# A change to a kernel

A Trainium2 kernel in Tile for eight cores. Each change is traced through the code before it is run; then its result is given, and at the end why.

## The inputs

From the reference program:

~~~python
D_MODEL = 1024
BATCH = 1
SEQ = 2048
DEPTH = 1
D_MIX = 2 * D_MODEL
D_ATT = D_MIX // 2
ATT_HEAD_DIM = 64
ATT_HEADS = D_ATT // ATT_HEAD_DIM
ATT_STEPS = 128
DILATIONS = (1, 4, 16)
D_SSM = D_MIX - D_ATT
SSM_HEAD_DIM = 64
SSM_HEADS = D_SSM // SSM_HEAD_DIM
SSM_GROUPS = 2
SSM_STATE = 128
CONV_WIDTH = 4
CHUNK = 128
D_CONV = D_SSM + 2 * SSM_GROUPS * SSM_STATE
D_IN_PROJ = 4 * D_ATT + D_SSM + D_CONV + SSM_HEADS
SPLITS = (D_ATT, 2 * D_ATT, 3 * D_ATT, 4 * D_ATT, 4 * D_ATT + D_SSM, 4 * D_ATT + D_SSM + D_CONV)
NORM_EPS = 1e-5
kernel_name = 'hybrid_dilated_attn_ssd_block'
_drawn_inputs = setup_float32
def setup_float32(seed: int = 0) -> dict:
    key = jax.random.key(0)
    ks = jax.random.split(key, 14)
    beta = (8.0 * DEPTH) ** -0.25
    f32 = jnp.float32
    x = jax.random.normal(ks[0], (BATCH, SEQ, D_MODEL), f32)
    col_scale = np.ones((D_IN_PROJ,), np.float32)
    col_scale[2 * D_ATT:3 * D_ATT] = beta
    col_scale[4 * D_ATT + D_SSM:4 * D_ATT + 2 * D_SSM] = beta
    w_in = jax.random.normal(ks[1], (DEPTH, D_MODEL, D_IN_PROJ), f32) * (D_MODEL ** -0.5) * jnp.asarray(col_scale)
    conv_w = jax.random.normal(ks[2], (DEPTH, CONV_WIDTH, D_CONV), f32) * (CONV_WIDTH ** -0.5)
    conv_b = 0.02 * jax.random.normal(ks[3], (DEPTH, D_CONV), f32)
    dt0 = jnp.exp(jax.random.uniform(ks[4], (DEPTH, SSM_HEADS), f32, math.log(1e-3), math.log(1e-1)))
    dt_bias = dt0 + jnp.log(-jnp.expm1(-dt0))
    a_log = jnp.log(jax.random.uniform(ks[5], (DEPTH, SSM_HEADS), f32, 1.0, 16.0))
    d_skip = 1.0 + 0.1 * jax.random.normal(ks[6], (DEPTH, SSM_HEADS), f32)
    att_norm_g = 1.0 + 0.1 * jax.random.normal(ks[7], (DEPTH, D_ATT), f32)
    ssm_norm_g = 1.0 + 0.1 * jax.random.normal(ks[8], (DEPTH, D_SSM), f32)
    w_out = jax.random.normal(ks[9], (DEPTH, D_MIX, D_MODEL), f32) * (D_MIX ** -0.5) * beta
    ln_g = 1.0 + 0.1 * jax.random.normal(ks[10], (DEPTH, D_MODEL), f32)
    ln_b = 0.02 * jax.random.normal(ks[11], (DEPTH, D_MODEL), f32)
    return {'x': x, 'w_in': w_in, 'conv_w': conv_w, 'conv_b': conv_b, 'dt_bias': dt_bias,
            'a_log': a_log, 'd_skip': d_skip, 'att_norm_g': att_norm_g, 'ssm_norm_g': ssm_norm_g,
            'w_out': w_out, 'ln_g': ln_g, 'ln_b': ln_b}
def setup_float32(seed=0):
    import zlib
    import numpy as np
    out = dict(_drawn_inputs(seed))
    spreads = {}
    factors = {'conv_b': 3.806, 'ln_b': 2.849, 'd_skip': 2.683}
    for name, (base, spread) in spreads.items():
        noise = np.random.default_rng([zlib.crc32(name.encode()), seed]).standard_normal(out[name].shape)
        drawn = base * np.exp(spread * noise) if base else spread * noise
        out[name] = __import__('jax').numpy.asarray(drawn.astype(out[name].dtype))
    for name, factor in factors.items():
        out[name] = (out[name] * factor).astype(out[name].dtype)
    return out
def setup_inputs():
    return {k: jnp.asarray(v).astype(jnp.bfloat16) for k, v in setup_float32(0).items()}
~~~

## The kernel

This version passes the check below. Parts that the changes do not touch are left out, as marked.

~~~python
import numpy as np
import ml_dtypes
import concourse.bass as bass
from concourse import mybir
from concourse.libnrt import ArmIdentity, get_dma_mask_from_physical
BF = mybir.dt.bfloat16
F32 = mybir.dt.float32
ACTF = mybir.ActivationFunctionType
OP = mybir.AluOpType
DIL = (1, 4, 16)
ALPHA = 2.0 ** 0.25
EPS = 1e-5
NPBF = ml_dtypes.bfloat16
GS = {1: 32, 4: 10, 16: 4}
NG = {1: 4, 4: 13, 16: 32}
G0 = {1: 13, 4: 17, 16: 30}
def input_shard_spec():
    return {}
def _split3(v):
    v = np.asarray(v, np.float32)
    hi = v.astype(NPBF).astype(np.float32)
    mid = (v - hi).astype(NPBF).astype(np.float32)
    lo = (v - hi - mid).astype(NPBF).astype(np.float32)
    return hi, mid, lo
def _tables():
    p = np.arange(128)
    ident = np.eye(128)
    tri = (p[:, None] <= p[None, :]).astype(np.float32)
    ones = np.ones((128, 128))
# ... lines 30 to 45 left out
    for H in range(2):
# ... lines 47 to 71 left out
def kernel(tc, ins, outs):
    nc = tc.nc
    x, w_in, w_out, out = ins["x"], ins["w_in"], ins["w_out"], outs[0]
# ... lines 75 to 81 left out
    pid = nc.partition_id()
    GROUPS = [list(range(8))]
    by_logical = {ArmIdentity(i, n=128).logical: ArmIdentity(i, n=128) for i in range(128)}
    from contextlib import ExitStack
    with ExitStack() as st:
        cp = st.enter_context(tc.sbuf_pool(name="cp", bufs=1))
        ps = st.enter_context(tc.psum_pool(name="ps", bufs=6))
        pj = st.enter_context(tc.psum_pool(name="pj", bufs=2))
        wk = st.enter_context(tc.sbuf_pool(name="wk", bufs=2))
        early = ExitStack()
        ep = early.enter_context(tc.sbuf_pool(name="ep", bufs=1))
        def bank(dt=F32, shape=(128, 512)):
            return ps.tile(list(shape), dt, tag="ps", name="psb")
        def pbank():
            return pj.tile([128, 512], F32, tag="pj", name="pjb")
        HS = (slice(0, 64), slice(64, 128))
        S512 = lambda c: slice(c * 512, (c + 1) * 512)
        wo = cp.tile([128, 16, 1024], BF, name="wo")
        xT = [wo[:, 4 * c:4 * c + 4, :].rearrange("p a (b f) -> p (a b) f", b=2) for c in range(4)]
        offs = {"q": pid * 128, "k": pid * 128 + 1024, "v": pid * 128 + 2048,
                "xs": pid * 128 + 5120, "za": pid * 128 + 3072, "zs": pid * 128 + 4096}
        wt = {n: ep.tile([128, 8, 128], BF, name=f"w_{n}") for n in offs}
        wbc = ep.tile([128, 8, 66], BF, name="wbc")
        def load_w(n, eng=None):
            (eng or nc.scalar).dma_start(out=wt[n][:], in_=w_in[0, :, bass.ds(offs[n], 128)].rearrange("(k p) c -> p k c", p=128))
        def load_x(c, eng=None, k0=0, k1=8):
            (eng or nc.sync).dma_start_transpose(out=xT[c][:, k0:k1, :], in_=x[0, c * 512:(c + 1) * 512, k0 * 128:k1 * 128])
        load_x(0)
        load_w("q")
        load_w("k")
        load_x(1)
        bcoff = (pid & 4) * 32 + (pid & 1) * 64 + (pid & 2) * 128
        nc.scalar.dma_start(out=wbc[:, :, 0:64], in_=w_in[0, :, bass.ds(bcoff + 6144, 64)].rearrange("(k p) c -> p k c", p=128))
        nc.scalar.dma_start(out=wbc[:, :, 64:66], in_=w_in[0, :, bass.ds(pid * 2 + 6656, 2)].rearrange("(k p) c -> p k c", p=128))
        zero = ep.tile([128, 512], BF, name="zero")
        nc.vector.memset(zero[:], 0.0)
        def warm(n, src):
            p = bank()
            for _ in range(n):
                nc.tensor.matmul(p[:], src[:, 0:128], src[:], start=True, stop=True)
        warm(25, zero)
        base = ep.tile([128, 448], F32, name="base")
        sm = cp.tile([128, 3, 2], BF, name="sm")
        for i, n in enumerate(("dt_bias", "a_log", "d_skip")):
            nc.gpsimd.dma_start(out=sm[:, i, :], in_=ins[n][0:1, bass.ds(pid * 2, 2)].to_broadcast([128, 2]))
        scol = cp.tile([128, 6], F32, name="scol")
        nc.gpsimd.dma_start(out=scol[:], in_=t_scol[bass.ds(pid, 1), :, :].rearrange("a p f -> p (a f)"))
        nc.gpsimd.dma_start(out=base[:], in_=t_base[:])
        consts = cp.tile([128, 512], BF, name="consts")
        nc.gpsimd.dma_start(out=consts[:], in_=t_const[:])
        ident, tri, gmask, ones = (consts[:, i * 128:(i + 1) * 128] for i in range(4))
        load_w("v"); load_w("xs", nc.sync)
        prm = cp.tile([32, 128], BF, name="prm")
        nc.vector.memset(prm[:], 0.0)
        prmb = ep.tile([1, 2, 128], BF, name="prmb")
        cw, cb = ins["conv_w"], ins["conv_b"]
        def load_prm():
            for i, (o, n, at) in enumerate(((pid * 128, 128, 0), (bcoff + 1024, 64, 0), (bcoff + 1024, 64, 64))):
                row = 0 if i == 0 else 4
                nc.gpsimd.dma_start(out=prm[row:row + 4, at:at + n], in_=cw[0, :, bass.ds(o, n)])
                nc.gpsimd.dma_start(out=prmb[:, row // 4, at:at + n], in_=cb[:, bass.ds(o, n)])
            nc.gpsimd.dma_start(out=prm[10:18, :], in_=ins["att_norm_g"].rearrange("o (k p) -> (o k) p", p=128))
            nc.gpsimd.dma_start(out=prm[18:26, :], in_=ins["ssm_norm_g"].rearrange("o (k p) -> (o k) p", p=128))
        augL = cp.tile([128, 5, 128], BF, name="augL")
        AUG = cp.tile([128, 2048], BF, name="AUG")
        def late_loads():
            load_x(2); load_x(3)
            load_w("za", nc.sync); load_w("zs", nc.sync)
            nc.sync.dma_start(out=augL[:], in_=t_aug[bass.ds(pid, 1), :, :].rearrange("a p (v f) -> p (a v) f", v=5))
            nc.sync.dma_start(out=AUG[0:64, :], in_=t_pat[:])
            nc.sync.dma_start(out=AUG[64:128, :], in_=t_pat[:])
        late_loads()
        MK = {0: (0, 256), 1: (256, 512), (2, 0): (512, 576), (2, 1): (576, 704)}
        masks = ep.tile([128, 2, 704], F32, name="masks")
        for di, (a, b, o) in enumerate(((0, 256, 0), (0, 256, 256), (256, 448, 512))):
            for hh in range(2):
                nc.vector.tensor_scalar(masks[:, hh, o:o + b - a], base[:, a:b], scol[:, hh * 3 + di:hh * 3 + di + 1], None, OP.mult)
        load_prm()
        Vd = [cp.tile([128, 16, 3, 64], BF, name=f"V{d}") for d in DIL]
        for t in Vd:
            nc.gpsimd.memset(t[:, :, 1:2, :], 1.0)
        prmT = cp.tile([128, 32], F32, name="prmT")
        dg = ep.tile([128, 8, 128], BF, name="dg")
        dcol = cp.tile([128, 1], F32, name="dcol")
        acol = cp.tile([128, 2], F32, name="acol")
        bl2 = cp.tile([128, 8], F32, name="bl2")
# ... lines 168 to 171 left out
        def params():
            pp = bank(BF, (128, 32))
            nc.tensor.transpose(pp[:], prm[:], ident[0:32, 0:32])
            nc.vector.tensor_copy(prmT[:], pp[:])
            for k in (4, 5, 6, 7, 0, 1, 2, 3):
                nc.vector.tensor_scalar(dg[:, k, :], ident, prmT[:, k:k + 1], None, OP.mult)
        def params2():
            nc.vector.tensor_scalar(dcol[0:64], sm[0:64, 2, 0:1], 0.5, None, OP.mult)
            nc.vector.tensor_scalar(dcol[64:128], sm[64:128, 2, 1:2], 0.5, None, OP.mult)
            nc.scalar.activation(acol[:], sm[:, 1, :], ACTF.Exp)
            nc.vector.tensor_scalar(acol[:], acol[:], -1.0, None, OP.mult)
        def proj(n, c):
            p = pbank()
            w = wt[n]
            for k in range(8):
                nc.tensor.matmul(p[:], w[:, k, :], xT[c][:, k, :], start=(k == 0), stop=(k == 7))
            return p
        qT = cp.tile([128, 2048], BF, name="qT")
        kT = cp.tile([128, 2048], BF, name="kT")
        vT = ep.tile([128, 2048], BF, name="vT")
        m = [cp.tile([128, 16, 2], BF, name=f"m{d}") for d in DIL]
        qk16 = cp.tile([128, 2, 16, 128], BF, name="qk16")
        q16, k16 = qk16[:, 0, :, :], qk16[:, 1, :, :]
        q4 = lambda t, n, r: t[:, n * 512 + r: (n + 1) * 512: 4]
        def ttr(dst, src, msk):
            jk = ep.tile([128, 256], BF, tag="junk", name="junk", bufs=2)
            n = src.shape[-1]
            nc.vector.tensor_tensor_reduce(jk[:, 0:n], src, msk, 1.0, -3e38, OP.add, OP.max, dst)
        def q_proj(c):
            p = proj("q", c)
            nc.scalar.mul(qT[:, S512(c)], p[:], 0.125)
            nc.gpsimd.tensor_copy(q16[:, :, c * 32:(c + 1) * 32], qT[:, S512(c)].rearrange("p (j r) -> p r j", r=16))
        def k_proj(c):
            p = proj("k", c)
            nc.scalar.copy(kT[:, S512(c)], p[:])
            nc.gpsimd.tensor_copy(k16[:, :, c * 32:(c + 1) * 32], kT[:, S512(c)].rearrange("p (j r) -> p r j", r=16))
        def v_proj(c):
            p = proj("v", c)
            nc.scalar.copy(vT[:, S512(c)], p[:])
        def pass1_d1(c, half):
            if True:
                S = [bank(), bank()]
# ... lines 214 to 224 left out
        def pass1_d4(c, half):
            if True:
                S = [bank(), bank()]
# ... lines 228 to 238 left out
        def pass1_d16(H, gs):
# ... lines 240 to 242 left out
            for g in gs:
                S = [bank(), bank()]
# ... lines 245 to 253 left out
        def vprep(di, n):
            p = bank(BF, (128, 4, 128))
            for i in range(4):
                if di == 0:
                    src = vT[:, (4 * n + i) * 128:(4 * n + i + 1) * 128]
                elif di == 1:
                    src = q4(vT, n, i)
                nc.tensor.transpose(p[:, i, :], src, ident[:])
            nc.scalar.copy(Vd[di][:, 4 * n:4 * n + 4, 0::2, :], p[:].rearrange("p t (h e) -> p t h e", h=2))
        def vprep16(H, g):
            p = bank(BF, (128, 4, 128))
            for i in range(4):
                r = 4 * g + i
                nc.tensor.transpose(p[64 * H:64 * H + 64, i, :], vT[:, 1024 * H + r:1024 * (H + 1):16], ident[:])
            nc.scalar.copy(Vd[2][64 * H:64 * H + 64, 4 * g:4 * g + 4, 0::2, :], p[64 * H:64 * H + 64].rearrange("p t (h e) -> p t h e", h=2))
        raw = ep.tile([128, 2051], BF, name="rawxs")
        nc.gpsimd.memset(raw[:, 0:3], 0.0)
        rbc = [ep.tile([128, 515], BF, name=f"rbc{H}") for H in range(2)]
        nc.gpsimd.memset(rbc[0][0:64, 0:3], 0.0)
        dtr = ep.tile([66, 2, 2048], BF, name="dtr")
        xsT = cp.tile([128, 2048], BF, name="xsT")
        BT = cp.tile([128, 2048], BF, name="BT")
        CT = cp.tile([128, 2048], BF, name="CT")
        bcx = [nc.dram_tensor(f"bcx{H}", [1024, 512], BF) for H in range(2)]
        zT = {n: cp.tile([128, 2048], BF, name=f"z{n}") for n in ("za", "zs")}
        def bcdt(c):
            p = pbank()
            for k in range(8):
                nc.tensor.matmul(p[0:66, :], wbc[:, k, :], xT[c][:, k, :], start=(k == 0), stop=(k == 7))
            H, lo = c // 2, 64 * (c % 2)
            nc.scalar.copy(rbc[H][lo:lo + 64, 3:515], p[0:64, :])
            if c < 3:
                n = c + 1
                nc.scalar.copy(rbc[n // 2][64 * (n % 2):64 * (n % 2) + 64, 0:3], p[0:64, 509:512])
            dr = slice(64, 66)
            nc.scalar.copy(dtr[dr, 0, S512(c)], p[dr, :])
            nc.vector.tensor_tensor(dtr[dr, 1, S512(c)], p[dr, :], dtr[dr, 0, S512(c)], OP.subtract)
        def conv(src, o, wrow, brow, dst):
            a = bank()
            for k in range(4):
                nc.tensor.matmul(a[:], dg[:, wrow + k, :], src[:, o + k:o + k + 512], start=(k == 0), stop=False)
            nc.tensor.matmul(a[:], prmb[:, brow - 8, :], ones[0:1, 0:1].to_broadcast([1, 512]), start=False, stop=True)
            t = wk.tile([128, 512], BF, tag="tanh", name="tanh")
            nc.scalar.activation(t[:], a[:], ACTF.Tanh, scale=0.5)
            nc.vector.scalar_tensor_tensor(dst, t[:], 1.0, a[:], OP.add, OP.mult)
        def exchange(H):
            sb = wk.tile([128, 512], BF, tag="sbc", name="sbc")
            conv(rbc[H], 0, 4, 9, sb[:])
            with tc.collective(replica_groups=GROUPS, shared_outs=[bcx[H][:]], sems=1) as cc:
                (recv,) = cc.sems
                cc.remote_dma_broadcast_einops(bcx[H][:], sb[:], remote_sem=recv, repeat="R p f -> S (R p) f")
                cc.wait_inc(recv, 16, acquire=[bcx[H][:]])
            for t, T in enumerate((BT, CT)):
                for i in range(2):
                    nc.gpsimd.dma_start(out=T[64 * i:64 * i + 64, H * 1024:(H + 1) * 1024].rearrange("p (t f) -> p t f", t=2),
                                      in_=bcx[H][bass.ds((pid & 4) * 128 + (2 * t + i) * 128, 128), :].rearrange("(t p) f -> p t f", t=2))
        def xs_proj(c):
            p = proj("xs", c)
            nc.scalar.copy(raw[:, 3 + c * 512:3 + (c + 1) * 512], p[:])
            conv(raw, c * 512, 0, 8, xsT[:, S512(c)])
        def gate(n, c):
            p = proj(n, c)
            t = wk.tile([128, 512], BF, tag="tanh", name="tanh")
            nc.scalar.activation(t[:], p[:], ACTF.Tanh, scale=0.5)
            nc.vector.scalar_tensor_tensor(zT[n][:, S512(c)], t[:], 1.0, p[:], OP.add, OP.mult)
        sv = {}
        cl = lambda n, d=F32: cp.tile([128, 32], d, name=n)
        c3 = lambda t: t.rearrange("p (c h) -> p c h", h=2)
        def dt_a():
            pd = bank(F32, (128, 32))
            for i in range(16):
                for j in range(2):
                    nc.tensor.matmul(pd[:, 2 * i:2 * i + 2], dtr[64:66, j, i * 128:(i + 1) * 128], ident[64:66, 64:66], start=(j == 0), stop=(j == 1))
            d0 = cl("d0")
            nc.vector.tensor_tensor(c3(d0[:]), c3(pd[:]), sm[:, 0:1, :].to_broadcast([128, 16, 2]), OP.add)
            ab = cl("ab")
            nc.scalar.activation(ab[:], d0[:], ACTF.Abs)
            nc.scalar.activation(ab[:], ab[:], ACTF.Exp, scale=-1.0)
            nc.scalar.activation(ab[:], ab[:], ACTF.Ln, bias=1.0)
            dt = cl("dt")
            nc.vector.scalar_tensor_tensor(dt[:], d0[:], 0.0, ab[:], OP.max, OP.add)
            hdt = cl("hdt")
            nc.vector.tensor_scalar(hdt[:], dt[:], 0.5, None, OP.mult)
            adt = cl("adt")
            nc.vector.tensor_tensor(c3(adt[:]), c3(dt[:]), acol[:].unsqueeze(1).to_broadcast([128, 16, 2]), OP.mult)
            ahi, alo = cl("ahi", BF), cl("alo", BF)
            nc.vector.tensor_copy(ahi[:], adt[:])
            nc.vector.tensor_tensor(alo[:], adt[:], ahi[:], OP.subtract)
            sv.update(hdt=hdt, ahi=ahi, alo=alo)
# ... lines 343 to 357 left out
        def mrep(c):
            H, jo = c // 2, (c % 2) * 32
            R = [bank() for _ in range(3)]
# ... lines 361 to 369 left out
            t = wk.tile([128, 2, 512], BF, tag="mr", name="mr")
# ... lines 371 to 376 left out
        def pt_tiles(c, v):
            i0 = 1 if (v == 1 and c == 0) else 0
            res = []
            S = [bank(), bank()]
            for hh in range(2):
# ... lines 382 to 384 left out
                else:
                    rhs = AUG[h, S512(c)].rearrange("p (j r) -> p r j", r=4)
                nc.tensor.matmul(S[hh][:, i0 * 128:], augL[h, v, :], rhs, start=True, stop=False, skip_group_check=True)
            for i in range(i0, 4):
                for hh in range(2):
                    h = HS[hh]
                    if v < 2:
                        kb = 4 * c + i - v
                        l, r = kT[h, kb * 128:(kb + 1) * 128], qT[h, (4 * c + i) * 128:(4 * c + i + 1) * 128]
                    else:
                        l, r = q4(kT, c - (v - 2), i)[h], q4(qT, c, i)[h]
                    nc.tensor.matmul(S[hh][:, i * 128:(i + 1) * 128], l, r, start=False, stop=(i == 3), skip_group_check=True)
            for hh in range(2):
                P = wk.tile([128, 4, 128], BF, tag="P", name="P", bufs=8)
                pf = P[:].rearrange("p t q -> p (t q)")
                nc.scalar.activation(pf[:, i0 * 128:], S[hh][:, i0 * 128:], ACTF.Exp)
                sgn = 1 if v % 2 == 0 else -1
                nc.gpsimd.affine_select(P[:, i0:, :], P[:, i0:, :], [[0, 4 - i0], [sgn, 128]], OP.is_ge, 0.0, base=0, channel_multiplier=-sgn)
                res.append(P)
            return res
        def pt16(H):
            nk = 64 * (H + 1)
            res = []
            for g in range(2):
                S = [bank(), bank()]
# ... lines 410 to 419 left out
                for hh in range(2):
                    P = wk.tile([128, 8, 64], BF, tag="P16", name="P16", bufs=4)
# ... lines 422 to 426 left out
        at = {}
        def att_p(c, v):
            at.setdefault(c, {})[v] = pt_tiles(c, v)
        def att_p16(H):
            at[("p16", H)] = pt16(H)
        def att_pv(c):
            H = c // 2
            nk = 64 * (H + 1)
            tiles, P16 = at[c], at[("p16", H)]
            O = [bank(), bank()]
            vsl = lambda di, t, hh: Vd[di][:, t, hh:hh + 2, :]
            for hh in range(2):
                first = True
                for i in range(4):
                    nc.tensor.matmul(O[hh][:, i * 128:(i + 1) * 128], vsl(0, 4 * c + i, hh), tiles[0][hh][:, i, :], start=first, stop=False, skip_group_check=True)
                    first = False
                for i in range(4):
                    if 4 * c + i > 0:
                        nc.tensor.matmul(O[hh][:, i * 128:(i + 1) * 128], vsl(0, 4 * c + i - 1, hh), tiles[1][hh][:, i, :], start=False, stop=False, skip_group_check=True)
                for i in range(4):
                    nc.tensor.matmul(O[hh][:, i::4], vsl(1, 4 * c + i, hh), tiles[2][hh][:, i, :], start=False, stop=False, skip_group_check=True)
                    if c > 0:
                        nc.tensor.matmul(O[hh][:, i::4], vsl(1, 4 * c - 4 + i, hh), tiles[3][hh][:, i, :], start=False, stop=False, skip_group_check=True)
                for r in range(16):
                    P = P16[(r // 8) * 2 + hh]
                    jo = (c % 2) * 32
                    nc.tensor.matmul(O[hh][:, r::16], Vd[2][0:nk, r, hh:hh + 2, :], P[0:nk, r % 8, jo:jo + 32],
                                     start=False, stop=(r == 15), skip_group_check=True)
            Lr = wk.tile([1, 2, 512], BF, tag="Lr", name="Lr", bufs=2)
            nc.scalar.copy(Lr[:, 0, :], O[0][64:65, :])
            nc.scalar.copy(Lr[:, 1, :], O[1][0:1, :])
            tiles["O"], tiles["L"] = O, Lr
        def att_l(c):
            Lr = at[c]["L"]
            pl = bank(F32, (128, 8))
            for hh in range(2):
                for i in range(4):
                    nc.tensor.matmul(pl[:, hh * 4 + i:hh * 4 + i + 1], Lr[:, hh, i * 128:(i + 1) * 128], ones[0:1, 0:1], start=True, stop=True)
            rc = wk.tile([128, 8], F32, tag="rc", name="rc")
            nc.vector.reciprocal(rc[:], pl[:])
            rcb = wk.tile([128, 8], BF, tag="rcb", name="rcb")
            nc.vector.tensor_copy(rcb[:], rc[:])
            at[c]["rcb"] = rcb
        def att_o(c):
            O, rcb = at[c]["O"], at[c]["rcb"]
            pr = bank()
            for hh in range(2):
                for i in range(4):
                    nc.tensor.matmul(pr[HS[hh], i * 128:(i + 1) * 128], rcb[:, hh * 4 + i:hh * 4 + i + 1].to_broadcast([128, 64]), ident[:], start=True, stop=True)
            gz = wk.tile([128, 512], BF, tag="gz", name="gz")
            nc.vector.tensor_tensor(gz[:], pr[:], zT["za"][:, S512(c)], OP.mult)
            for hh in range(2):
                nc.vector.tensor_tensor(attT[HS[hh], S512(c)], O[hh][HS[hh], :], gz[HS[hh], :], OP.mult)
        hst = cp.tile([128, 5, 128], F32, name="hst")
# ... lines 481 to 483 left out
        def ssd_g(g):
            pg = bank()
            for i in range(4):
                sl = slice((4 * g + i) * 128, (4 * g + i + 1) * 128)
                nc.tensor.matmul(pg[:, i * 128:(i + 1) * 128], BT[:, sl], CT[:, sl], start=True, stop=True)
            Gm = wk.tile([128, 4, 128], BF, tag="Gm", name="Gm")
            nc.vector.tensor_tensor(Gm[:], pg[:].rearrange(r4, t=4), gmask.unsqueeze(1).to_broadcast([128, 4, 128]), OP.mult)
            sd[g] = {"Gm": Gm, "M": [], "C": []}
        def ssd_m(g, hh):
# ... lines 493 to 499 left out
            E = wk.tile([128, 512], BF, tag="E", name="E")
            nc.scalar.activation(E[:], pc[:], ACTF.Exp, bias=bl2[:, 0:1])
            D = wk.tile([128, 4, 128], F32, tag="D", name="D")
            csb = s["cs"][:].rearrange("p (c h) -> p c h", h=2)[:, go // 2:go // 2 + 4, hh:hh + 1].to_broadcast([128, 4, 128])
            nc.vector.tensor_tensor(D[:], pc[:].rearrange(r4, t=4), csb, OP.min)
            Dx = wk.tile([128, 4, 128], BF, tag="Dx", name="Dx")
# ... lines 506 to 508 left out
            M = wk.tile([128, 4, 128], BF, tag="M", name="M", bufs=4)
            nc.vector.tensor_tensor(M[:], d["Gm"][:], Dx[:], OP.mult)
            Cp = wk.tile([128, 512], BF, tag="Cp", name="Cp", bufs=4)
# ... lines 512 to 514 left out
        def ssd_t(g):
# ... lines 516 to 519 left out
            xg = wk.tile([128, 8, 64], BF, tag="xg", name="xg")
            xgd = wk.tile([128, 8, 64], BF, tag="xgd", name="xgd")
# ... lines 522 to 527 left out
            Bs = wk.tile([128, 4, 128], BF, tag="Bs", name="Bs")
            nc.scalar.copy(Bs[:], pb[:])
            d.update(xg=xg, xgd=xgd, Bs=Bs)
        def ssd_s(g):
# ... lines 532 to 535 left out
            prev = wk.tile([128, 4, 128], BF, tag="prev", name="prev")
# ... lines 537 to 545 left out
        def ssd_y(g):
            d = sd[g]
            Ms, Cs, xg, prev = d["M"], d["C"], d["xg"], d["prev"]
            py = bank()
            for i in range(4):
                for hh in range(2):
                    o = py[hh * 64:hh * 64 + 64, i * 128:(i + 1) * 128]
                    nc.tensor.matmul(o, xg[:, 2 * i + hh, :], Ms[hh][:, i, :], start=(i == 0), stop=False, skip_group_check=True)
                    nc.tensor.matmul(o, prev[:, i, hh * 64:hh * 64 + 64], Cs[hh][:, i * 128:(i + 1) * 128], start=False, stop=(i == 3), skip_group_check=True)
            yv = wk.tile([128, 512], BF, tag="yv", name="yv")
            nc.vector.scalar_tensor_tensor(yv[:], xsT[:, S512(g)], dcol[:], py[:], OP.mult, OP.add)
            nc.gpsimd.tensor_tensor(ssmT[:, S512(g)], yv[:], zT["zs"][:, S512(g)], OP.mult)
        def weave(*streams):
            items = []
            for si, (lo, hi, L) in enumerate(streams):
                tot, cum = sum(c for c, _ in L), 0.0
                for n, (c, f) in enumerate(L):
                    items.append((lo + (hi - lo) * (cum + c / 2) / tot, si, n, f))
                    cum += c
            for _, _, _, f in sorted(items, key=lambda t: t[:3]):
                f()
        def th(cost, f, *a):
            return (cost, lambda: f(*a))
        def p1(c):
            return [th(0.6, pass1_d1, c, h) for h in range(2)] + [th(0.6, pass1_d4, c, h) for h in range(2)]
        def att(c):
            return [th(1.2, att_p, c, v) for v in range(4) if v < 3 or c > 0] + [th(2.5, att_pv, c), th(0.5, att_l, c), th(0.6, att_o, c)]
        def ssd(g):
            return [th(0.4, ssd_g, g), th(0.6, ssd_m, g, 0), th(0.6, ssd_m, g, 1), th(0.6, ssd_t, g), th(0.4, ssd_s, g), th(1.0, ssd_y, g)]
        def vp(c):
            return [th(0.3, vprep, 0, c), th(0.3, vprep, 1, c)]
        def d16(H):
            return [th(0.7, pass1_d16, H, (g,)) for g in range(1 + H)]
        def vp16(H):
            return [th(0.3, vprep16, H, g) for g in range(4)]
        def wo_load(i):
            nc.sync.dma_start(out=wo[:, 4 * i:4 * i + 4, :], in_=w_out[0, 512 * i:512 * (i + 1), :].rearrange("(k p) c -> p k c", p=128))
        rx = {(t, 0): cp.tile([128, 8, 128], BF, name=f"rx{t}0") for t in "as"}
        rx.update({(t, c): cp.tile([128, 8, 64], BF, name=f"rx{t}{c}") for t in "as" for c in (2, 3)})
        mix = {"a": attT, "s": ssmT}
        def a2a(parts, seg, stream=None):
            lo, n = (0, 1024) if seg == 0 else (512 * seg, 512)
            with tc.collective(replica_groups=GROUPS, shared_outs=[rx[t, seg][:] for t in parts], sems=1, stream=stream) as cc:
                tot = 0
                for t in parts:
                    tot += cc.remote_dma_broadcast_einops(rx[t, seg][:], mix[t][:, lo:lo + n].rearrange("p (s f) -> p s f", s=8),
                                                          remote_sem=cc.sems[0], rearrange="R p S f -> S p R f")
                cc.wait_inc(cc.sems[0], tot, acquire=[rx[t, seg][:] for t in parts])
                return cc.last_trigger
        P = 2.12
        q_proj(0); k_proj(0)
        pr = lambda *L: [th(P, f, *a) for f, *a in L]
        weave((0, 1, pr((bcdt, 0), (v_proj, 0), (q_proj, 1), (k_proj, 1), (bcdt, 1), (xs_proj, 0), (q_proj, 2), (k_proj, 2), (bcdt, 2),
                        (v_proj, 1), (q_proj, 3), (k_proj, 3), (bcdt, 3), (xs_proj, 1))),
              (0.0, 0.25, p1(0)), (0.36, 0.37, [th(0.1, params), th(0.1, exchange, 0), th(0.1, params2)]),
              (0.3, 0.5, p1(1)), (0.5, 0.6, d16(0)), (0.3, 0.4, vp(0)), (0.8, 0.95, vp(1) + vp16(0)), (0.65, 0.95, p1(2)))
        lpc = {}
        def late_tiles():
            early.close()
            lp = lpc["lp"] = st.enter_context(tc.sbuf_pool(name="lp", bufs=1))
            lpc["ev", 0] = lp.tile([128, 8, 1024], BF, name="ev0")
            lpc["ev", 2] = qk16[:].rearrange("p a r j -> p (a r j)").rearrange("p (r f) -> p r f", r=8)
            lpc["ev", 3] = wo[:, 8:12, :].rearrange("p a f -> p (a f)").rearrange("p (r f) -> p r f", r=8)
            lng = lpc["lng"] = lp.tile([128, 2, 1024], BF, name="lng")
            lnq = lpc["lnq"] = lp.tile([128, 2, 512], BF, name="lnq")
            xr[0] = lp.tile([128, 1024], BF, name="xr0")
            nc.sync.dma_start(out=xr[0][:], in_=x[0, bass.ds(pid * 128, 128), :])
            for i, n in enumerate(("ln_g", "ln_b")):
                nc.sync.dma_start(out=lng[:, i, :], in_=ins[n][0:1, :].to_broadcast([128, 1024]))
            for c in (2, 3):
                xr[c] = lp.tile([128, 512], BF, name=f"xr{c}")
            for h in range(2):
                for i, n in enumerate(("ln_g", "ln_b")):
                    nc.sync.dma_start(out=lnq[HS[h], i, :], in_=ins[n][0:1, S512(h)].to_broadcast([64, 512]))
                for c in (2, 3):
                    nc.sync.dma_start(out=xr[c][HS[h], :], in_=x[0, bass.ds(pid * 64 + c * 512, 64), S512(h)])
            pair = lpc["pair"] = lp.tile([128, 256], F32, name="pair")
            nc.sync.dma_start(out=pair[:], in_=t_pair[:])
        xr, vv, stats = {}, {}, {}
        def wo_scale(k):
            nc.vector.tensor_scalar(wo[:, k, :], wo[:, k, :], prmT[:, 10 + k:11 + k], None, OP.mult)
        A2 = ALPHA * ALPHA
        def rms(t, seg):
            r = rx["as"[t], seg]
            f = r.shape[-1]
            sq = wk.tile([128, 8, 128], BF, tag="sq", name="sq", bufs=1)
            nc.scalar.activation(sq[:, :, 0:f], r[:], ACTF.Square)
            pq = bank(F32, (128, 1))
            for o in range(0, 128, f):
                for k in range(8):
                    nc.tensor.matmul(pq[o:o + f, :], sq[:, k, 0:f], ones[:, 0:1], start=(k == 0), stop=(k == 7))
            sc = wk.tile([128, 1], F32, tag="sc", name="sc", bufs=4)
            nc.vector.tensor_scalar(sc[:], pq[:], A2 / 1024.0, 4 * EPS * A2, OP.mult, OP.add)
            nc.gpsimd.tensor_tensor(sc[:], sc[:], bl2[:, 1:2], OP.pow)
            rx["sc", seg, t] = sc
        def out_mm(t, n, first):
# ... lines 642 to 646 left out
            if 0 not in vv:
                vv[0] = lpc["lp"].tile([128, 1024], F32, name="v0")
                stats[0] = wk.tile([128, 2, 6], F32, tag="stats", name="stats")
# ... lines 650 to 653 left out
        def out_mmq(c, t, first):
            r = rx["as"[t], c]
            po = pbank()
            for k in range(8):
                for n in range(2):
                    nc.tensor.matmul(po[HS[n], :], r[:, k, :], wo[:, 8 * t + k, S512(n)], start=(k == 0), stop=(k == 7), skip_group_check=True)
            if c not in vv:
                vv[c] = lpc["lp"].tile([128, 512], F32, name=f"v{c}")
            v = vv[c]
            nc.vector.scalar_tensor_tensor(v[:], po[:], rx["sc", c, t][:], (xr[c] if first else v)[:], OP.mult, OP.add)
        def out_ln():
            v = vv[0]
            mv = wk.tile([128, 2], F32, tag="mv", name="mv")
            nc.vector.bn_aggr(mv[:], stats[0][:].rearrange("p a b -> p (a b)"))
            rs = wk.tile([128, 1], F32, tag="rs", name="rs")
            nc.vector.tensor_scalar(rs[:], mv[:, 1:2], EPS / A2, None, OP.add)
            nc.gpsimd.tensor_tensor(rs[:], rs[:], bl2[:, 1:2], OP.pow)
            lp, lng = lpc["lp"], lpc["lng"]
            ob = lp.tile([128, 1024], BF, name="ob0")
            nc.vector.scalar_tensor_tensor(v[:], v[:], mv[:, 0:1], lng[:, 0, :], OP.subtract, OP.mult)
            nc.vector.scalar_tensor_tensor(ob[:], v[:], rs[:], lng[:, 1, :], OP.mult, OP.add)
            ev = lpc["ev", 0]
            with tc.collective(replica_groups=GROUPS, shared_outs=[ev[:]], sems=1, stream="rows") as cc:
                cc.remote_dma_broadcast_einops(ev[:], ob[:], remote_sem=cc.sems[0], repeat="R p f -> S p R f")
                cc.wait_inc(cc.sems[0], 16, acquire=[ev[:]])
            nc.sync.dma_start(out=out[0, 0:1024, :].rearrange("(r p) c -> p r c", p=128), in_=ev[:])
        def out_lnq(c):
            v, lp, lnq, pair = vv[c], lpc["lp"], lpc["lnq"], lpc["pair"]
            stat = wk.tile([128, 6], F32, tag="statq", name="statq")
            nc.vector.bn_stats(stat[:], v[:])
            mv = wk.tile([128, 2], F32, tag="mv", name="mv")
            nc.vector.bn_aggr(mv[:], stat[:])
            pm = bank(F32, (128, 4))
            nc.tensor.matmul(pm[:, 0:2], pair[:, 0:128], mv[:], start=True, stop=True)
            nc.tensor.matmul(pm[:, 2:3], pair[:, 128:256], mv[:, 0:1], start=True, stop=True)
            mc = wk.tile([128, 3], F32, tag="mc", name="mc")
            nc.vector.tensor_tensor(mc[:], pm[:, 0:3], bl2[:, 4:7], OP.add)
            rs = wk.tile([128, 1], F32, tag="rs", name="rs")
            nc.vector.scalar_tensor_tensor(rs[:], mc[:, 2:3], mc[:, 2:3], mc[:, 1:2], OP.mult, OP.add)
            nc.gpsimd.tensor_tensor(rs[:], rs[:], bl2[:, 1:2], OP.pow)
            ob = lpc["ob", c] = lp.tile([128, 512], BF, name=f"ob{c}")
            nc.vector.scalar_tensor_tensor(v[:], v[:], mc[:, 0:1], lnq[:, 0, :], OP.subtract, OP.mult)
            nc.vector.scalar_tensor_tensor(ob[:], v[:], rs[:], lnq[:, 1, :], OP.mult, OP.add)
        def gather(cc, sem, c):
            for arm in tc.SwitchCoreId([mybir.EngineType.Pool], n=128):
                rank = arm.logical % 8
                to = by_logical[arm.logical - rank]
                cc.remote_dma(lpc["ev", c][:, rank, :], lpc["ob", c][:], remote_sem=sem, pid=to.pa.pnc, routing_id=to.pa.rid,
                              dma_engine_mask=get_dma_mask_from_physical(int(arm), int(to)))
        def gathered(cc, sem, c):
            for arm in tc.SwitchCoreId([mybir.EngineType.Pool], n=128):
                if arm.logical % 8 == 0:
                    masks_in = [get_dma_mask_from_physical(int(by_logical[arm.logical + r]), int(arm)) for r in range(8)]
                    cc.wait_inc(sem, sum(bin(mk).count("1") for mk in masks_in), acquire=[lpc["ev", c]])
        def out_write(c, after=None):
            for n in range(2):
                w = nc.sync.dma_start(out=out[0, S512(c), S512(n)].rearrange("(r p) c -> p r c", p=64), in_=lpc["ev", c][HS[n], :, :])
                if after is not None:
                    tc.add_manual_dep(w.ins, after.ins.name, mybir.DependencyInfo(mybir.DependencyClass.Sync, mybir.DependencyReason.DATA),
                                      reason="the exchange goes ahead of the store on the DMA engines")
        def out_half(t, first):
            return [th(P, out_mm, t, n, first) for n in range(2)]
        ws = lambda ks: [th(0.1, wo_scale, k) for k in ks]
        weave((0, 54, pr((gate, "za", 0), (gate, "zs", 0)) + [th(0.01, wo_load, 0)] + pr((gate, "za", 1), (gate, "zs", 1)) + [th(0.01, wo_load, 1)]
                      + pr((v_proj, 2), (xs_proj, 2), (v_proj, 3), (gate, "zs", 2), (gate, "za", 2)) + [th(0.01, wo_load, 2)]
                      + pr((xs_proj, 3), (gate, "zs", 3), (gate, "za", 3)) + [th(0.01, wo_load, 3)]),
              (0, 1, [th(0.1, exchange, 1)]), (1, 4, [th(1, dt_a), th(1, dt_b)]),
              (0, 40, [th(1.6, mrep, 0), th(1.6, mrep, 1), th(2.5, att_p16, 0)] + att(0) + att(1)),
              (8, 44, ssd(0) + ssd(1)),
              (5, 16, p1(3)), (16, 24, d16(1)),
              (25, 28, vp(2)), (34, 40, vp(3) + vp16(1)),
              (45, 46, [th(1, a2a, "s", 0, "s"), th(1, a2a, "a", 0)]),
              (36, 76, [th(1.6, mrep, 2), th(1.6, mrep, 3), th(2.5, att_p16, 1)] + att(2)), (64, 97, att(3)[:-1]),
              (44, 78, ssd(2) + ssd(3) + [th(0.1, a2a, "s", 3, "s")]),
              (77.1, 77.2, [th(0.1, a2a, "sa", 2)]),
              (40, 45, ws(range(8))), (50, 54, ws(range(8, 12))),
              (52, 54, [th(1, rms, 0, 0), th(1, rms, 1, 0)]),
              (55, 72, [th(0.01, late_tiles)] + out_half(0, True) + ws(range(12, 16)) + out_half(1, False) + [th(0.1, out_ln)]))
        rms(1, 2)
        out_mmq(2, 1, True)
        att_o(3)
        sent = a2a("a", 3)
        rms(0, 2)
        out_mmq(2, 0, False)
        rms(1, 3)
        out_mmq(3, 1, True)
        out_lnq(2)
        with tc.collective(replica_groups=GROUPS, shared_outs=[lpc["ev", 2], lpc["ev", 3]], sems=2, stream="gather", alternate_barrier_sems=True) as cc:
            gather(cc, cc.sems[0], 2)
            warm(6, consts)
            rms(0, 3)
            out_mmq(3, 0, False)
            out_lnq(3)
            gather(cc, cc.sems[1], 3)
            gathered(cc, cc.sems[0], 2)
            gathered(cc, cc.sems[1], 3)
# ... lines 750 to 752 left out
~~~

## The check

Each version is built for the chip and then run in the instruction-level simulator with its race detector on. The run must end, and the outputs must be finite and agree with the reference within bounds. A version can fail by a data race, a semaphore race, a deadlock, NaN or inf, wrong values, a read of memory that it has not written, or a refusal by the build. The simulator fills memory that was never written with NaN and refuses most reads of bytes that still belong to an earlier tile. Tile gives a tile its slot at its first write; tiles of one tag take their slots in the order in which the code first writes them, while other ready work may be reordered; a deadlock over slots is found when the kernel is built.

## Change 1, to the kernel above

~~~diff
--- before.py
+++ after.py
@@ -101,18 +101,20 @@
         offs = {"q": pid * 128, "k": pid * 128 + 1024, "v": pid * 128 + 2048,
                 "xs": pid * 128 + 5120, "za": pid * 128 + 3072, "zs": pid * 128 + 4096}
         wt = {n: ep.tile([128, 8, 128], BF, name=f"w_{n}") for n in offs}
-        wbc = ep.tile([128, 8, 66], BF, name="wbc")
+        wbc = ep.tile([128, 8, 64], BF, name="wbc")
+        wdt = ep.tile([128, 8, 32], BF, name="wdt")
         def load_w(n, eng=None):
             (eng or nc.scalar).dma_start(out=wt[n][:], in_=w_in[0, :, bass.ds(offs[n], 128)].rearrange("(k p) c -> p k c", p=128))
         def load_x(c, eng=None, k0=0, k1=8):
             (eng or nc.sync).dma_start_transpose(out=xT[c][:, k0:k1, :], in_=x[0, c * 512:(c + 1) * 512, k0 * 128:k1 * 128])
+        nc.vector.memset(wdt[:], 0.0)
         load_x(0)
         load_w("q")
         load_w("k")
         load_x(1)
         bcoff = (pid & 4) * 32 + (pid & 1) * 64 + (pid & 2) * 128
-        nc.scalar.dma_start(out=wbc[:, :, 0:64], in_=w_in[0, :, bass.ds(bcoff + 6144, 64)].rearrange("(k p) c -> p k c", p=128))
-        nc.scalar.dma_start(out=wbc[:, :, 64:66], in_=w_in[0, :, bass.ds(pid * 2 + 6656, 2)].rearrange("(k p) c -> p k c", p=128))
+        nc.scalar.dma_start(out=wbc[:], in_=w_in[0, :, bass.ds(bcoff + 6144, 64)].rearrange("(k p) c -> p k c", p=128))
+        nc.scalar.dma_start(out=wdt[:, :, 0:2], in_=w_in[0, :, bass.ds(pid * 2 + 6656, 2)].rearrange("(k p) c -> p k c", p=128))
         zero = ep.tile([128, 512], BF, name="zero")
         nc.vector.memset(zero[:], 0.0)
         def warm(n, src):
@@ -133,13 +135,14 @@
         load_w("v"); load_w("xs", nc.sync)
         prm = cp.tile([32, 128], BF, name="prm")
         nc.vector.memset(prm[:], 0.0)
-        prmb = ep.tile([1, 2, 128], BF, name="prmb")
+        prmb = ep.tile([1, 128], BF, name="prmb")
         cw, cb = ins["conv_w"], ins["conv_b"]
         def load_prm():
             for i, (o, n, at) in enumerate(((pid * 128, 128, 0), (bcoff + 1024, 64, 0), (bcoff + 1024, 64, 64))):
                 row = 0 if i == 0 else 4
                 nc.gpsimd.dma_start(out=prm[row:row + 4, at:at + n], in_=cw[0, :, bass.ds(o, n)])
-                nc.gpsimd.dma_start(out=prmb[:, row // 4, at:at + n], in_=cb[:, bass.ds(o, n)])
+                dst = prm[8:9] if i == 0 else prmb
+                nc.gpsimd.dma_start(out=dst[:, at:at + n], in_=cb[:, bass.ds(o, n)])
             nc.gpsimd.dma_start(out=prm[10:18, :], in_=ins["att_norm_g"].rearrange("o (k p) -> (o k) p", p=128))
             nc.gpsimd.dma_start(out=prm[18:26, :], in_=ins["ssm_norm_g"].rearrange("o (k p) -> (o k) p", p=128))
         augL = cp.tile([128, 5, 128], BF, name="augL")
@@ -161,7 +164,7 @@
         for t in Vd:
             nc.gpsimd.memset(t[:, :, 1:2, :], 1.0)
         prmT = cp.tile([128, 32], F32, name="prmT")
-        dg = ep.tile([128, 8, 128], BF, name="dg")
+        dg = ep.tile([128, 4, 128], BF, name="dg")
         dcol = cp.tile([128, 1], F32, name="dcol")
         acol = cp.tile([128, 2], F32, name="acol")
         bl2 = cp.tile([128, 8], F32, name="bl2")
@@ -173,8 +176,8 @@
             pp = bank(BF, (128, 32))
             nc.tensor.transpose(pp[:], prm[:], ident[0:32, 0:32])
             nc.vector.tensor_copy(prmT[:], pp[:])
-            for k in (4, 5, 6, 7, 0, 1, 2, 3):
-                nc.vector.tensor_scalar(dg[:, k, :], ident, prmT[:, k:k + 1], None, OP.mult)
+            for k in range(4):
+                nc.vector.tensor_scalar(dg[:, k, :], ident, prmT[:, 4 + k:5 + k], None, OP.mult)
         def params2():
             nc.vector.tensor_scalar(dcol[0:64], sm[0:64, 2, 0:1], 0.5, None, OP.mult)
             nc.vector.tensor_scalar(dcol[64:128], sm[64:128, 2, 1:2], 0.5, None, OP.mult)
@@ -187,7 +190,8 @@
                 nc.tensor.matmul(p[:], w[:, k, :], xT[c][:, k, :], start=(k == 0), stop=(k == 7))
             return p
         qT = cp.tile([128, 2048], BF, name="qT")
-        kT = cp.tile([128, 2048], BF, name="kT")
+        big = cp.tile([128, 4, 2048], BF, name="big")
+        kT, xsT, BT, CT = (big[:, i, :] for i in range(4))
         vT = ep.tile([128, 2048], BF, name="vT")
         m = [cp.tile([128, 16, 2], BF, name=f"m{d}") for d in DIL]
         qk16 = cp.tile([128, 2, 16, 128], BF, name="qk16")
@@ -270,29 +274,37 @@
         nc.gpsimd.memset(raw[:, 0:3], 0.0)
         rbc = [ep.tile([128, 515], BF, name=f"rbc{H}") for H in range(2)]
         nc.gpsimd.memset(rbc[0][0:64, 0:3], 0.0)
-        dtr = ep.tile([66, 2, 2048], BF, name="dtr")
-        xsT = cp.tile([128, 2048], BF, name="xsT")
-        BT = cp.tile([128, 2048], BF, name="BT")
-        CT = cp.tile([128, 2048], BF, name="CT")
+        dtr = ep.tile([128, 2, 512], BF, name="dtr")
         bcx = [nc.dram_tensor(f"bcx{H}", [1024, 512], BF) for H in range(2)]
         zT = {n: cp.tile([128, 2048], BF, name=f"z{n}") for n in ("za", "zs")}
-        def bcdt(c):
+        def bc_proj(H):
             p = pbank()
             for k in range(8):
-                nc.tensor.matmul(p[0:66, :], wbc[:, k, :], xT[c][:, k, :], start=(k == 0), stop=(k == 7))
-            H, lo = c // 2, 64 * (c % 2)
-            nc.scalar.copy(rbc[H][lo:lo + 64, 3:515], p[0:64, :])
-            if c < 3:
-                n = c + 1
-                nc.scalar.copy(rbc[n // 2][64 * (n % 2):64 * (n % 2) + 64, 0:3], p[0:64, 509:512])
-            dr = slice(64, 66)
-            nc.scalar.copy(dtr[dr, 0, S512(c)], p[dr, :])
-            nc.vector.tensor_tensor(dtr[dr, 1, S512(c)], p[dr, :], dtr[dr, 0, S512(c)], OP.subtract)
+                for i in range(2):
+                    nc.tensor.matmul(p[HS[i], :], wbc[:, k, :], xT[2 * H + i][:, k, :], start=(k == 0), stop=(k == 7), skip_group_check=True)
+            nc.scalar.copy(rbc[H][:, 3:515], p[:])
+            nc.scalar.copy(rbc[H][64:128, 0:3], p[0:64, 509:512])
+            if H == 0:
+                nc.scalar.copy(rbc[1][0:64, 0:3], p[64:128, 509:512])
+        def dt_proj():
+            p = pbank()
+            for k in range(8):
+                for c in range(4):
+                    nc.tensor.matmul(p[32 * c:32 * c + 32, :], wdt[:, k, :], xT[c][:, k, :], start=(k == 0), stop=(k == 7), skip_group_check=True)
+            nc.scalar.copy(dtr[:, 0, :], p[:])
+            nc.vector.tensor_tensor(dtr[:, 1, :], p[:], dtr[:, 0, :], OP.subtract)
         def conv(src, o, wrow, brow, dst):
-            a = bank()
-            for k in range(4):
-                nc.tensor.matmul(a[:], dg[:, wrow + k, :], src[:, o + k:o + k + 512], start=(k == 0), stop=False)
-            nc.tensor.matmul(a[:], prmb[:, brow - 8, :], ones[0:1, 0:1].to_broadcast([1, 512]), start=False, stop=True)
+            if wrow == 0:
+                wv = lambda k: prmT[:, k:k + 1]
+                a = ep.tile([128, 512], F32, tag="conv", name="conv", bufs=2)
+                nc.scalar.activation(a[:], src[:, o:o + 512], ACTF.Identity, bias=prmT[:, brow:brow + 1], scale=wv(0))
+                for k in range(1, 4):
+                    nc.vector.scalar_tensor_tensor(a[:], src[:, o + k:o + k + 512], wv(k), a[:], OP.mult, OP.add)
+            else:
+                a = bank()
+                for k in range(4):
+                    nc.tensor.matmul(a[:], dg[:, k, :], src[:, o + k:o + k + 512], start=(k == 0), stop=False)
+                nc.tensor.matmul(a[:], prmb[:], ones[0:1, 0:1].to_broadcast([1, 512]), start=False, stop=True)
             t = wk.tile([128, 512], BF, tag="tanh", name="tanh")
             nc.scalar.activation(t[:], a[:], ACTF.Tanh, scale=0.5)
             nc.vector.scalar_tensor_tensor(dst, t[:], 1.0, a[:], OP.add, OP.mult)
@@ -321,9 +333,10 @@
         c3 = lambda t: t.rearrange("p (c h) -> p c h", h=2)
         def dt_a():
             pd = bank(F32, (128, 32))
-            for i in range(16):
+            for i in range(4):
                 for j in range(2):
-                    nc.tensor.matmul(pd[:, 2 * i:2 * i + 2], dtr[64:66, j, i * 128:(i + 1) * 128], ident[64:66, 64:66], start=(j == 0), stop=(j == 1))
+                    nc.tensor.matmul(pd[:].rearrange("p (c i h) -> p i c h", c=4, i=4)[:, i], dtr[:, j, i * 128:(i + 1) * 128],
+                                     ident.rearrange("p (c f) -> p c f", f=32)[:, :, 0:2], start=(j == 0), stop=(j == 1))
             d0 = cl("d0")
             nc.vector.tensor_tensor(c3(d0[:]), c3(pd[:]), sm[:, 0:1, :].to_broadcast([128, 16, 2]), OP.add)
             ab = cl("ab")
@@ -395,7 +408,7 @@
                         l, r = q4(kT, c - (v - 2), i)[h], q4(qT, c, i)[h]
                     nc.tensor.matmul(S[hh][:, i * 128:(i + 1) * 128], l, r, start=False, stop=(i == 3), skip_group_check=True)
             for hh in range(2):
-                P = wk.tile([128, 4, 128], BF, tag="P", name="P", bufs=8)
+                P = wk.tile([128, 4, 128], BF, tag="P", name="P", bufs=12)
                 pf = P[:].rearrange("p t q -> p (t q)")
                 nc.scalar.activation(pf[:, i0 * 128:], S[hh][:, i0 * 128:], ACTF.Exp)
                 sgn = 1 if v % 2 == 0 else -1
@@ -595,15 +608,15 @@
         P = 2.12
         q_proj(0); k_proj(0)
         pr = lambda *L: [th(P, f, *a) for f, *a in L]
-        weave((0, 1, pr((bcdt, 0), (v_proj, 0), (q_proj, 1), (k_proj, 1), (bcdt, 1), (xs_proj, 0), (q_proj, 2), (k_proj, 2), (bcdt, 2),
-                        (v_proj, 1), (q_proj, 3), (k_proj, 3), (bcdt, 3), (xs_proj, 1))),
-              (0.0, 0.25, p1(0)), (0.36, 0.37, [th(0.1, params), th(0.1, exchange, 0), th(0.1, params2)]),
+        weave((0, 1, pr((v_proj, 0), (q_proj, 1), (k_proj, 1), (bc_proj, 0), (xs_proj, 0), (q_proj, 2), (k_proj, 2),
+                        (v_proj, 1), (q_proj, 3), (k_proj, 3), (bc_proj, 1), (dt_proj,), (xs_proj, 1))),
+              (0.0, 0.25, p1(0)), (0.28, 0.32, [th(0.1, params), th(0.1, exchange, 0), th(0.1, params2)]),
               (0.3, 0.5, p1(1)), (0.5, 0.6, d16(0)), (0.3, 0.4, vp(0)), (0.8, 0.95, vp(1) + vp16(0)), (0.65, 0.95, p1(2)))
         lpc = {}
         def late_tiles():
             early.close()
             lp = lpc["lp"] = st.enter_context(tc.sbuf_pool(name="lp", bufs=1))
-            lpc["ev", 0] = lp.tile([128, 8, 1024], BF, name="ev0")
+            lpc["ev", 0] = big[:].rearrange("p a (b f) -> p (a b) f", b=2)
             lpc["ev", 2] = qk16[:].rearrange("p a r j -> p (a r j)").rearrange("p (r f) -> p r f", r=8)
             lpc["ev", 3] = wo[:, 8:12, :].rearrange("p a f -> p (a f)").rearrange("p (r f) -> p r f", r=8)
             lng = lpc["lng"] = lp.tile([128, 2, 1024], BF, name="lng")
@@ -669,14 +682,11 @@
             nc.vector.tensor_scalar(rs[:], mv[:, 1:2], EPS / A2, None, OP.add)
             nc.gpsimd.tensor_tensor(rs[:], rs[:], bl2[:, 1:2], OP.pow)
             lp, lng = lpc["lp"], lpc["lng"]
-            ob = lp.tile([128, 1024], BF, name="ob0")
-            nc.vector.scalar_tensor_tensor(v[:], v[:], mv[:, 0:1], lng[:, 0, :], OP.subtract, OP.mult)
-            nc.vector.scalar_tensor_tensor(ob[:], v[:], rs[:], lng[:, 1, :], OP.mult, OP.add)
-            ev = lpc["ev", 0]
-            with tc.collective(replica_groups=GROUPS, shared_outs=[ev[:]], sems=1, stream="rows") as cc:
-                cc.remote_dma_broadcast_einops(ev[:], ob[:], remote_sem=cc.sems[0], repeat="R p f -> S p R f")
-                cc.wait_inc(cc.sems[0], 16, acquire=[ev[:]])
-            nc.sync.dma_start(out=out[0, 0:1024, :].rearrange("(r p) c -> p r c", p=128), in_=ev[:])
+            ob = lpc["ob", 0] = lp.tile([128, 1024], BF, name="ob0")
+            for i in range(2):
+                ns = S512(i)
+                nc.vector.scalar_tensor_tensor(v[:, ns], v[:, ns], mv[:, 0:1], lng[:, 0, ns], OP.subtract, OP.mult)
+                nc.vector.scalar_tensor_tensor(ob[:, ns], v[:, ns], rs[:], lng[:, 1, ns], OP.mult, OP.add)
         def out_lnq(c):
             v, lp, lnq, pair = vv[c], lpc["lp"], lpc["lnq"], lpc["pair"]
             stat = wk.tile([128, 6], F32, tag="statq", name="statq")
@@ -707,7 +717,11 @@
                     cc.wait_inc(sem, sum(bin(mk).count("1") for mk in masks_in), acquire=[lpc["ev", c]])
         def out_write(c, after=None):
             for n in range(2):
-                w = nc.sync.dma_start(out=out[0, S512(c), S512(n)].rearrange("(r p) c -> p r c", p=64), in_=lpc["ev", c][HS[n], :, :])
+                if c == 0:
+                    o, e = out[0, 0:1024, S512(n)].rearrange("(r p) c -> p r c", p=128), lpc["ev", 0][:, :, S512(n)]
+                else:
+                    o, e = out[0, S512(c), S512(n)].rearrange("(r p) c -> p r c", p=64), lpc["ev", c][HS[n], :, :]
+                w = nc.sync.dma_start(out=o, in_=e)
                 if after is not None:
                     tc.add_manual_dep(w.ins, after.ins.name, mybir.DependencyInfo(mybir.DependencyClass.Sync, mybir.DependencyReason.DATA),
                                       reason="the exchange goes ahead of the store on the DMA engines")
@@ -723,18 +737,24 @@
               (5, 16, p1(3)), (16, 24, d16(1)),
               (25, 28, vp(2)), (34, 40, vp(3) + vp16(1)),
               (45, 46, [th(1, a2a, "s", 0, "s"), th(1, a2a, "a", 0)]),
-              (36, 76, [th(1.6, mrep, 2), th(1.6, mrep, 3), th(2.5, att_p16, 1)] + att(2)), (64, 97, att(3)[:-1]),
+              (36, 74, [th(1.6, mrep, 2), th(1.6, mrep, 3), th(2.5, att_p16, 1)] + att(2)), (64, 90, att(3)[:-3]),
               (44, 78, ssd(2) + ssd(3) + [th(0.1, a2a, "s", 3, "s")]),
               (77.1, 77.2, [th(0.1, a2a, "sa", 2)]),
               (40, 45, ws(range(8))), (50, 54, ws(range(8, 12))),
               (52, 54, [th(1, rms, 0, 0), th(1, rms, 1, 0)]),
-              (55, 72, [th(0.01, late_tiles)] + out_half(0, True) + ws(range(12, 16)) + out_half(1, False) + [th(0.1, out_ln)]))
+              (58, 88, [th(0.01, late_tiles)] + out_half(0, True) + ws(range(12, 16)) + out_half(1, False) + [th(0.1, out_ln)]))
+        att_pv(3)
         rms(1, 2)
         out_mmq(2, 1, True)
+        rms(0, 2)
+        with tc.collective(replica_groups=GROUPS, shared_outs=[lpc["ev", 0]], sems=1, stream="gather", alternate_barrier_sems=True) as cc:
+            gather(cc, cc.sems[0], 0)
+            gathered(cc, cc.sems[0], 0)
+        att_l(3)
+        out_mmq(2, 0, False)
         att_o(3)
         sent = a2a("a", 3)
-        rms(0, 2)
-        out_mmq(2, 0, False)
+        out_write(0, sent)
         rms(1, 3)
         out_mmq(3, 1, True)
         out_lnq(2)
~~~

### Trace

**Step 1. Hunks.**
- `wbc` narrows to 64 columns; new `wdt` [128,8,32] is zeroed, then its columns 0:2 are loaded.
- `prmb` becomes [1,128]; the xs bias goes to `prm[8:9]`.
- `dg` keeps four diagonals, from `prmT` columns 4 to 7.
- `kT, xsT, BT, CT` become views of one tile `big`.
- `bcdt` splits into `bc_proj(H)` and `dt_proj`; `dtr` becomes [128,2,512].
- The xs `conv` moves to Scalar and Vector with an fp32 tile of tag "conv" in `ep`.
- `dt_a` runs four token blocks.
- Tag "P" gets 12 buffers.
- The weave positions move; `att_pv(3)` and `att_l(3)` move after the weave.
- `ev 0` becomes a view of `big`; the "rows" broadcast goes and a gather to rank 0 replaces it; `out_write(0, sent)` stores the result.

**Step 2. Are wdt and prm fully written?** `nc.vector.memset(wdt[:], 0.0)` covers all columns, and the overlapping DMA is ordered after it as a WAW dependency. `prm` is zeroed whole; `dst = prm[8:9] if i == 0 else prmb` loads row 8 with 128 values (at=0, n=128), and `prmb` gets 0:64 and 64:128. Rows 0 to 7 hold taps and rows 10 to 25 hold norms, so row 8 was free. The transpose makes `prmT[:, 8:9]` the xs bias, and xs `conv` receives `brow` 8.

**Step 3. bc_proj.** For H=0, `p[HS[i], :]` takes `xT[0]` on partitions 0–63 and `xT[1]` on 64–127. Both groups start at k=0 in one bank. Does one start clear the other's sum? The Trainium skill's PSUM page has the zero region as the bank times the quadrants written; these are quadrants 0–1 and 2–3, so the groups are independent. History: `rbc[0][64:128, 0:3]` from chunk 0's tail and `rbc[1][0:64, 0:3]` from chunk 1's; for H=1, `rbc[1][64:128, 0:3]` from chunk 2's. The memset covers `rbc[0][0:64, 0:3]`. All four halos are present.

**Step 4. dt_proj and dt_a indices.** Outputs start at 0, 32, 64 and 96, each of 32 partitions, one quadrant each. The TensorE page names 96 among the legal column starts. Partition 32c+h holds head h of chunk c and the rest are zero, so `dtr` is written on all 128 partitions. In `dt_a`, the right operand selects identity columns 32c+h, shape [128,4,2]; the result at (c,h) is `dtr[32c+h, i*128+t]`. The output column is 8c+2i+h, that is 2(4c+i)+h: for c=0,i=0 columns 0,1; c=2,i=1 columns 18,19; c=3,i=3 columns 30,31. This matches the old 2·chunk+h. Each i does j=0 then j=1 on its own columns before the next start, so a later start clears bits of finished columns only, and data survives.

**Step 5. xs conv operands.** Activation has per-partition fp32 scale and bias from `prmT`, bf16 input, fp32 SBUF output. Then three multiply-adds with `raw` and `a`, all starting at partition 0. Reads end at 1536+3+512=2051, the width of `raw`. Tap order 0 to 3 is as in the diagonal form. Is `prmT` written first? First weave: 13 items; `bc_proj(0)` centres at 0.269, `params` at 0.287, `exchange(0)` at 0.30, `xs_proj(0)` at 4.5/13=0.346. The producers come first.

**Step 6. Early pool closing.** `late_tiles` is at about 58. The last `ep` users are xs_proj(3) and the gates before 54, `vp(3)+vp16(1)` before 40 and `d16(1)` before 24, after `p1(3)` before 16; `dt_a` is before 4. All are traced before `early.close()`.

**Step 7. Slots of P.** The stream of `mrep(2)`, `mrep(3)`, `att_p16(1)` and att(2) costs 14.1 over 36–74, so `att_pv(2)` centres at 67.7. att(3)[:-3] places `att_p(3,0)` at 67.25, before it. Ten P tiles are then live. With eight buffers tiles nine and ten would wait on a later-traced reader; `bufs=12` holds them. The next, `att_p(3,1)` at 73.75, follows `att_pv(2)`. P16 for H=1 is four tiles, held until `att_pv(3)`, with no later allocation.

**Step 8. PSUM after the weave.** `att_pv(3)` holds two of six "ps" banks until `att_o(3)`; `rms(1,2)`, `rms(0,2)`, `att_l` and `att_o` need one each, and the two rms banks are freed by their Vector read. No slot cycle arises. `rms(0,2)` precedes `out_mmq(2,0)`, so its key exists; tag "sc" reaches four live at most, since segment 0's were used by `out_mm`.

**Step 9. Segment exchanges.** `a2a("sa", 2)` at 77.1 needs `att_o(2)` (73.2) and `ssd_y(2)` (58.4). `a2a("s", 3)` at 77.8 follows `ssd_y(3)` at 75.2. Order holds.

**Step 10. big as ev 0.** [128,4,2048] regroups to [128,8,1024]. Could a peer write rank rows over live kT, BT, CT or xsT on core 0? The last readers are `att_p(3,3)` at 86.75 and `ssd_y(3)`, both traced before the collective whose `shared_outs=[lpc["ev", 0]]` names those bytes; Tile tracks them. `att_pv(3)` reads only `Vd` and P tiles. `big` is fully written by all four views, so the store on the other cores meets initialised bytes.

**Step 11. What leaves with "rows".** The removed wait was `cc.wait_inc(cc.sems[0], 16, acquire=[ev[:]])`. `gathered(cc, cc.sems[0], 0)` replaces it on rank 0, counting mask bits over eight senders. Sources are [128,1024] into `[:, rank, :]`, equal shapes. `out_write(0, sent)` uses [128,8,512] on both sides for each n, covering rows 0–1023. Its read of `ev 0` follows the acquire.

**Step 12. Could the Pool wait on core 0 close a cycle?** Peers reach their gather after `out_ln` and `rms(0,2)`, all traced earlier than `a2a("a", 3)`; core 0's earlier exchanges are already traced before its wait. No peer's gather needs anything core 0 issues later. The two "gather" collectives use alternating barrier semaphores; how their semaphores are numbered is not printed, and the Trainium skill does not say.

**Step 13. Space.** `ep` changes by −32+512−256−1024−6144+4096 = −2848 bytes; "P" adds 4096; `big` equals its four parts. The early peak grows 1248 bytes per partition. The late pool loses 16 KiB. The total cannot be formed, since some allocations are left out; growth is small.

**Step 14. out_ln halves.** Both halves write `v` and `ob` over 0:512 and 512:1024 with the same `mv` and `rs`; the gather's read of `ob` covers both writes.

**Step 15. Weighing.** No printed line yields a certain fault. The riskiest new access is the peers' remote write into `big`, closed by `shared_outs=[lpc["ev", 0]]` coming after every reader. What remains is the 1248-byte growth and the reuse of the "gather" stream. The forecast is that the version passes.

Verdict before the run: it passes the check (chance of passing: 77 in 100).

### Result

The version passed the check.

## Why change 1 passed

A near version read memory that it had not written, or went out of bounds:

~~~text
concourse.bass_interp.WorkerFailure: Worker process crashed during simulation: 1 (exit code 1), 2 (exit code 1), 3 (exit code 1), 4 (exit code 1), 5 (exit code 1), 6 (exit code 1), 7 (exit code 1), 8 (exit code 1)
Worker 1 raised RuntimeError: Attempt to read data for sbuf tensor prmT_205 (id: 28) accessed memory that's uninitialized
(The other workers' errors are in this exception's `raised`, and on stderr.)
~~~

From that version to this one:

~~~diff
--- before.py
+++ after.py
@@ -611,5 +611,5 @@
         weave((0, 1, pr((v_proj, 0), (q_proj, 1), (k_proj, 1), (bc_proj, 0), (xs_proj, 0), (q_proj, 2), (k_proj, 2),
                         (v_proj, 1), (q_proj, 3), (k_proj, 3), (bc_proj, 1), (dt_proj,), (xs_proj, 1))),
-              (0.0, 0.25, p1(0)), (0.36, 0.37, [th(0.1, params), th(0.1, exchange, 0), th(0.1, params2)]),
+              (0.0, 0.25, p1(0)), (0.28, 0.32, [th(0.1, params), th(0.1, exchange, 0), th(0.1, params2)]),
               (0.3, 0.5, p1(1)), (0.5, 0.6, d16(0)), (0.3, 0.4, vp(0)), (0.8, 0.95, vp(1) + vp16(0)), (0.65, 0.95, p1(2)))
         lpc = {}
~~~

The weakest place is the first reader of the conv parameters. `conv` for xs now reads `prmT` directly, through `bias=prmT[:, brow:brow + 1]` and `wv(k)`, and only `params` writes that tile. A reader traced before the writer has no dependency to wait for.

The order comes from the sort in `weave`. The main stream now has 13 items. `bc_proj(0)` centres at 3.5/13 = 0.269 and `xs_proj(0)` at 4.5/13 = 0.346. With the range `(0.28, 0.32, ...)`, `params` centres at 0.287 and `exchange(0)` at 0.300. So the history rows and the parameters both precede their readers.

The near version kept `(0.36, 0.37, ...)`, where `params` centres at 0.362, after 0.346. The xs activation therefore read `prmT` before any write, and the message names `prmT_205` as uninitialized. The message does not name the instruction, but in the printed code that activation is the first to read the tile.

The earlier kernel could use 0.36 because its stream had 14 items with `xs_proj(0)` sixth, at 5.5/14 = 0.393, after `params`.

The rule, a writer must be traced before its first reader, comes from the code's ordering and the message. The sort line `sorted(items, key=lambda t: t[:3])` is what carries it.

On a chip. No chip run of this version is shown, and a pass in the simulator leaves that open.

The trace in hindsight. The forecast was right. Step 5 decided it: its 0.269, 0.287, 0.30 and 0.346 recount correctly, and they close exactly the fault the near version shows.

Step 12 is false in "Could the Pool wait on core 0 close a cycle?": `cc.wait_inc` without `block_collective` executes nothing and itself holds no engine; later accesses of `ev 0` on that core wait for the count.

The positions in steps 7, 9 and 10 (67.7, 67.25, 73.75, 73.2, 58.4, 77.8, 86.75) and step 13's −2848 and 1248 recount correctly.

The result settles step 12's doubt about the reused "gather" stream and step 13's about space, for this checker. Step 8's claim about segment 0's "sc" tiles rested on lines of `out_mm` that are left out.

To carry over. When a reader of a parameter tile is made direct, or items are added to or removed from a proportionally woven stream, recompute the centre of the writer and of its first reader, because the fixed ranges of the other streams no longer fall at the same items.
